# A change to a kernel

A Trainium2 kernel in Tile. Each change is traced through the code before it is run; then its result is given, and at the end why.

## The inputs

From the reference program:

~~~python
D_MODEL = 1024
BATCH = 1
SEQ = 256
DEPTH = 2
RWKV_HEADS = 8
RWKV_HEAD_DIM = 64
RWKV_WIDTH = RWKV_HEADS * RWKV_HEAD_DIM
DECAY_LORA = 64
AAA_LORA = 64
GATE_LORA = 128
RWKV_GN_EPS = 64e-5
RWKV_COLS = 3 * RWKV_WIDTH + DECAY_LORA + AAA_LORA + GATE_LORA
CONF_WIDTH = 256
CONF_CONV_WIDTH = 31
CONF_COLS = 2 * CONF_WIDTH
SHORT_WIDTH = 256
SHORT_CONV_WIDTH = 3
SHORT_COLS = 3 * SHORT_WIDTH
N_BRANCHES = 3
GATE_COLS = N_BRANCHES * D_MODEL
IN_COLS = RWKV_COLS + CONF_COLS + SHORT_COLS + GATE_COLS
D_FF = 2816
N_EXPERTS = 8
TOP_K = 2
EXPERT_FF = 2816
MOE_BLOCK = 256
LN_EPS = 1e-5
kernel_name = "hybrid_rwkv7_conformer_shortconv_moe_deepnorm"
~~~

The reference program's inputs, by name, type and shape:

~~~text
x: float32 [1, 256, 1024]
w_in: float32 [2, 1024, 6144]
rwkv_mu: float32 [2, 1792]
rwkv_w0: float32 [2, 512]
rwkv_w2: float32 [2, 64, 512]
rwkv_a0: float32 [2, 512]
rwkv_a2: float32 [2, 64, 512]
rwkv_g2: float32 [2, 128, 512]
rwkv_k_k: float32 [2, 512]
rwkv_k_a: float32 [2, 512]
rwkv_r_k: float32 [2, 8, 64]
rwkv_ln_g: float32 [2, 512]
rwkv_ln_b: float32 [2, 512]
rwkv_w_o: float32 [2, 512, 1024]
conf_dw: float32 [2, 31, 256]
conf_dw_b: float32 [2, 256]
conf_ln_g: float32 [2, 256]
conf_ln_b: float32 [2, 256]
conf_w_o: float32 [2, 256, 1024]
short_dw: float32 [2, 3, 256]
short_w_o: float32 [2, 256, 1024]
w_out: float32 [2, 1024, 1024]
ln1_g: float32 [2, 1024]
ln1_b: float32 [2, 1024]
ffn_w_gate: float32 [1, 1024, 2816]
ffn_w_up: float32 [1, 1024, 2816]
ffn_w_down: float32 [1, 2816, 1024]
moe_router: float32 [1, 1024, 8]
moe_w_gate: float32 [1, 8, 1024, 2816]
moe_w_up: float32 [1, 8, 1024, 2816]
moe_w_down: float32 [1, 8, 2816, 1024]
ln2_g: float32 [2, 1024]
ln2_b: float32 [2, 1024]
~~~

## The kernel

This version passes the check below. Parts that the changes do not touch are left out, as marked.

~~~python
import math
from contextlib import ExitStack
import numpy as np
import concourse.bass as bass
import concourse.bacc as bacc
import concourse.tile as tile
from concourse import mybir
from concourse.bass_utils import run_bass_kernel_spmd
F32 = mybir.dt.float32
F32R = mybir.dt.float32r
U32 = mybir.dt.uint32
I32 = mybir.dt.int32
# ... lines 13 to 15 left out
PSUM = bass.MemoryType.PSUM
D = 1024
T = 256
DEPTH = 2
NH = 8
CH = 4
FF = 2816
NE = 8
NJ = FF // 256
# ... lines 25 to 49 left out
NPAR = _n
def pack(inp):
# ... lines 52 to 54 left out
    def proj(w, pairs):
        for a, b in pairs:
            u = np.stack([w[:, c * 128:(c + 1) * 128].reshape(8, 128, 128) for c in (a, b)])
            units.append(u.transpose(2, 0, 1, 3).reshape(128, 2048))
    def outs(w, kt):
        n = 16 // kt
        u = w.reshape(kt, 128, 8 // n, n, 128).transpose(2, 1, 3, 0, 4)
        for g in range(8 // n):
            units.append(u[g].reshape(128, 2048))
    def rows(w):
        k = w.shape[0] // 256
        u = w.reshape(k, 2, 128, 1024).transpose(0, 2, 1, 3)
        for g in range(k):
            units.append(u[g].reshape(128, 2048))
    for l in range(DEPTH):
# ... lines 70 to 79 left out
        if l % 2 == 0:
# ... lines 81 to 84 left out
            for j in range(NJ):
                units.append(gu[2 * j].reshape(128, 2048))
                units.append(gu[2 * j + 1].reshape(128, 2048))
                units.append(dn[j].reshape(128, 2048))
        else:
            for e in range(NE):
# ... lines 91 to 94 left out
                for j in range(NJ):
                    units.append(gu[j, 0].reshape(128, 2048))
                    units.append(gu[j, 1].reshape(128, 2048))
                    units.append(dn[j].reshape(128, 2048))
# ... lines 99 to 101 left out
    par = np.empty((128, DEPTH, NPAR), np.float32)
    for l in range(DEPTH):
# ... lines 104 to 108 left out
        par[:, l, :] = np.concatenate(cols, axis=1)
    lora = np.stack([np.concatenate([np.concatenate([f["rwkv_w2"][l], f["rwkv_a2"][l]], axis=0),
# ... lines 111 to 113 left out
    arr = {
        "xtok": x.reshape(2, 128, D),
        "xT": x.T.reshape(8, 128, T).transpose(1, 0, 2),
        "wst": wst, "par": par, "lora": lora, "lnp": lnp, "router": router,
    }
    return {k: np.ascontiguousarray(v) for k, v in arr.items()}
class Net:
    A_TAGS = ("a", "Pi", "QR", "XV", "r", "k", "kk", "v", "RH")
    def __init__(self, ctx, tc, A, out, dbg=None, stop=None):
# ... lines 123 to 126 left out
        self.cst = ctx.enter_context(tc.tile_pool(name="cst", bufs=1))
        self.act = ctx.enter_context(tc.tile_pool(name="act", bufs=1))
        self.ring = ctx.enter_context(tc.tile_pool(name="ring", bufs=RING))
# ... lines 130 to 144 left out
    def fetch(self, src=None):
# ... lines 146 to 150 left out
        w = self.A["wst"][self.unit] if src is None else src
        if self.unit in CUT:
            for h in range(2):
                s = slice(h * 1024, (h + 1) * 1024)
# ... lines 155 to 159 left out
    def pick(self, pools, i):
        i %= sum(n for _, n in pools)
# ... lines 162 to 165 left out
    def split(self, src):
        pool = self.pick(self.hls, self.nhl)
        self.nhl += 1
        with ExitStack() as es:
# ... lines 170 to 173 left out
            self.nc.scalar.copy(hi, src)
            lo = pool.tile([128, 1024], F32R, name="lo")
            self.nc.vector.tensor_sub(lo, src, hi)
# ... lines 177 to 186 left out
    def after(self, n, ins):
        self.gates.append((self.nhl + n, ins))
# ... lines 189 to 194 left out
    def hilo(self, pool, src, shape, name, bufs=None):
        hi = pool.tile(shape, F32R, name=name + "h", bufs=bufs)
        lo = pool.tile(shape, F32R, name=name + "l", bufs=bufs)
        self.nc.scalar.copy(hi, src)
        self.nc.vector.tensor_sub(lo, src, hi)
        return hi, lo
    def constants(self):
        with self.tc.tile_pool(name="tmpc", bufs=1, side="right") as tp:
            self.constants_(tp)
    def constants_(self, tp):
# ... lines 205 to 207 left out
        self.ident = cst.tile([128, 128], F32, name="ident")
        nc.vector.tensor_scalar(self.ident, jp, 0.0, None, op0=OP.is_equal)
# ... lines 210 to 219 left out
        half = tp.tile([128, 1], F32, name="half")
        nc.vector.tensor_scalar(half, pf, 64.0, None, op0=OP.is_ge)
        sf = tp.tile([128, 1], F32, name="sf")
        self.stt(sf, half, -64.0, pf)
        mask = self.mc.tile([128, 128], F32, name="mask")
# ... lines 225 to 236 left out
        m1 = self.mc.tile([128, 64], F32, name="m1")
        m2 = self.mc.tile([128, 64], F32, name="m2")
        s2 = tp.tile([128, 1], F32, name="s2")
        t2 = tp.tile([128, 64], F32, name="t2")
        nc.vector.tensor_scalar(s2, sb, 2.0, None, op0=OP.is_ge)
        nc.vector.tensor_scalar(t2, tb, 2.0, None, op0=OP.is_ge)
        nc.vector.tensor_scalar(m2, t2, s2, None, op0=OP.is_gt)
        nc.vector.tensor_scalar(m1, tb, sb, None, op0=OP.is_gt)
        nc.vector.tensor_sub(m1, m1, m2)
        self.m1, self.m2 = m1, m2
        self.od = self.mc.tile([128, 1], F32, name="od")
        nc.vector.tensor_single_scalar(ci, si, 1, op=OP.bitwise_and)
        nc.vector.tensor_copy(self.od, ci)
        self.ev = self.mc.tile([128, 1], F32, name="ev")
        nc.vector.tensor_scalar(self.ev, self.od, -1.0, 1.0, op0=OP.mult, op1=OP.add)
        self.nev = self.mc.tile([128, 1], F32, name="nev")
        nc.vector.tensor_scalar(self.nev, self.ev, -1.0, None, op0=OP.mult)
        eyei = tp.tile([128, 256], I32, name="eyei")
        nc.gpsimd.iota(eyei, pattern=[[1, 16], [-1, 16]], base=0, channel_multiplier=0)
        self.eye = self.mc.tile([128, 16, 16], F32, name="eye")
        nc.vector.tensor_scalar(self.eye.rearrange("p a b -> p (a b)"), eyei, 0.0, None, op0=OP.is_equal)
        self.bd = self.mc.tile([128, 128], F32, name="bd")
        nc.vector.memset(self.bd, 0.0)
        nc.vector.memset(self.bd[0:64, 0:64], 1.0)
        nc.vector.memset(self.bd[64:128, 64:128], 1.0)
        self.bdm = self.mc.tile([128, 128], F32, name="bdm")
        nc.vector.tensor_scalar(self.bdm, self.bd, 1.0 / 64.0, None, op0=OP.mult)
        self.hs = self.mc.tile([128, 4, 8], F32, name="hs")
        nc.vector.memset(self.hs, 0.0)
        for i in range(4):
            for s in range(2):
                nc.vector.memset(self.hs[64 * s:64 * s + 64, i, 2 * i + s:2 * i + s + 1], 1.0)
        self.hsm = self.mc.tile([128, 4, 8], F32, name="hsm")
        nc.vector.tensor_scalar(self.hsm, self.hs, 1.0 / 64.0, None, op0=OP.mult)
        pt = self.pb()
        self.hsT = self.mc.tile([8, 4, 128], F32, name="hsT")
        for i in range(4):
            nc.tensor.transpose(pt[0:8, i * 128:(i + 1) * 128], self.hs[:, i, :], self.ident)
        nc.scalar.copy(self.hsT.rearrange("p a b -> p (a b)"), pt[0:8, :])
        self.onc = self.mc.tile([128, 128], F32, name="onc")
        nc.vector.memset(self.onc, 1.0 / 256.0)
# ... lines 278 to 286 stand in the diff
    def params(self):
        nc = self.nc
        self.par = self.mc.tile([128, DEPTH, NPAR], F32, name="par")
        nc.gpsimd.dma_start(self.par, self.A["par"])
        self.omu = self.mc.tile([128, DEPTH, 18], F32, name="omu")
        nc.vector.tensor_scalar(self.omu[:, :, 0:14], self.par[:, :, 0:14], -1.0, 1.0, op0=OP.mult, op1=OP.add)
        ka = PAR["k_a"][0]
        nc.vector.tensor_scalar(self.omu[:, :, 14:18], self.par[:, :, ka:ka + 4], -1.0, 1.0, op0=OP.mult, op1=OP.add)
    def p(self, l, name, i):
        c = PAR[name][0] + i
        return self.par[:, l, c:c + 1]
    def start(self):
        nc, A = self.nc, self.A
        raw = self.ring.tile([128, 2048], F32, name="raw")
        w = A["wst"][0]
        self.unit = 1
        with self.tc.tile_pool(name="xin", bufs=1) as xp:
            xf = xp.tile([128, 8, T], F32, name="xf")
            nc.sync.dma_start(raw[:, 0:1024], w[:, 0:1024])
            for g in range(2):
                nc.sync.dma_start(xf[:, 4 * g:4 * g + 4], A["xT"][:, 4 * g:4 * g + 4])
            nc.sync.dma_start(raw[:, 1024:2048], w[:, 1024:2048])
            self.first = [self.split(raw[:, 0:1024])]
            self.xTh = self.act.tile([128, 8, T], F32R, name="xTh")
            self.xTl = self.act.tile([128, 8, T], F32R, name="xTl")
            for g in range(2):
                s = slice(4 * g, 4 * g + 4)
                nc.scalar.copy(self.xTh[:, s], xf[:, s])
                nc.vector.tensor_sub(self.xTl[:, s], xf[:, s], self.xTh[:, s])
            self.first.append(self.split(raw[:, 1024:2048]))
    def proj(self, region, hl):
        hi, lo = hl
        for k in range(8):
            s = slice(k * 128, (k + 1) * 128)
            self.mm3(region, hi[:, s], lo[:, s], self.xTh[:, k], self.xTl[:, k], k == 0, k == 7)
    def proj2(self):
        ps = self.pa()
        first, self.first = self.first, None
        for c, hl in enumerate(first or self.halves()):
            self.proj(ps[:, c * 256:(c + 1) * 256], hl)
        return ps
    def proj2_steps(self):
        ps = self.pa()
        for c, hl in enumerate(self.halves()):
            self.proj(ps[:, c * 256:(c + 1) * 256], hl)
            yield
        return ps
    def mixer(self, l):
        nc, tc = self.nc, self.tc
        other = self.fill(l)
        def step(n=1):
            for _ in range(n):
                next(other, None)
        W, WA_ = self.rwb, self.rw
        def t4(name, dt=F32, bufs=None):
            return (WA_ if name in self.A_TAGS else W).tile([128, 4, T], dt, name=name, bufs=bufs)
        dst = {"r": t4("r"), "k": t4("k"), "v": t4("v")}
        wa = W.tile([128, T], F32, name="Ls")
        pg = W.tile([128, T], F32, name="Tm")
        def shifted(ps, ct):
            t = W.tile([128, T], F32, name="sh", bufs=2)
            nc.gpsimd.memset(t[:, 0:1], 0.0)
            nc.scalar.activation(t[:, 1:T], ps[:, 0:T - 1], AF.Copy, scale=self.p(l, "mu", ct))
            o = wa if ct == WA else pg if ct == PG else dst["rkv"[ct // 4]][:, ct % 4, :]
            self.stt(o, ps, self.omu[:, l, ct:ct + 1], t)
        a = t4("a")
        P = W.tile([128, 16, 65], F32, name="P")
        Pi = t4("Pi")
        g = t4("g")
        def lora_part():
            nc.scalar.activation(wa[0:64], wa[0:64], AF.Tanh)
            nc.scalar.activation(pg, pg, AF.Sigmoid)
            sig = t4("tmp", bufs=2)
            cs = t4("tmp", bufs=2)
# ... lines 361 to 368 stand in the diff
                                         bias=self.p(l, "a0", i + j))
                    nc.scalar.activation(sig[:, i + j], pss[1][:, j * T:(j + 1) * T], AF.Sigmoid,
                                         bias=self.p(l, "w0", i + j))
                    nc.vector.tensor_tensor_scan(cs[:, i + j], self.rst, sig[:, i + j], 0.0, OP.mult, OP.add)
            for i in range(0, 4, 2):
                ps = self.pb()
                for j in range(2):
                    nc.tensor.matmul(ps[:, j * T:(j + 1) * T],
                                     lhsT=lora[:, 512 + (i + j) * 128:512 + (i + j + 1) * 128],
                                     rhs=pg, start=True, stop=True)
                nc.scalar.copy(g[:, i:i + 2].rearrange("p a t -> p (a t)"), ps)
            nc.gpsimd.memset(P[:, :, 0:1], 1.0)
            csv = cs.rearrange("p a (c t) -> p (a c) t", t=64)
            nc.scalar.activation(P[:, :, 1:65], csv, AF.Exp, scale=-EDEC)
            nc.scalar.activation(Pi, cs, AF.Exp, scale=EDEC)
        for pair in PROJ_A:
            ps = self.proj2()
            if pair[0] == WA:
                lora = self.ring.tile([128, 2048], F32, name="raw")[:, 0:1024]
                nc.sync.dma_start(lora, self.A["lora"][l])
                if l == 0:
                    self.params()
                    self.constants()
            for c, ct in enumerate(pair):
                shifted(ps[:, c * T:(c + 1) * T], ct)
            if pair[0] == WA:
                lora_part()
        r, k, v = dst["r"], dst["k"], dst["v"]
        self.dump(f"r{l}", r)
        self.dump(f"k{l}", k)
        self.dump(f"v{l}", v)
        self.dump(f"g{l}", g)
        kk = t4("kk")
        sq = t4("tmp", bufs=2)
        for i in range(4):
            nc.vector.tensor_scalar(kk[:, i], k[:, i], self.p(l, "k_k", i), None, op0=OP.mult)
            nc.scalar.activation(sq[:, i], k[:, i], AF.Square, scale=self.p(l, "k_k", i))
        ps = self.pb()
        for i in range(4):
            nc.tensor.matmul(ps[0:8, 0:T], lhsT=self.hs[:, i], rhs=sq[:, i], start=i == 0, stop=i == 3)
        d2 = W.tile([8, T], F32, name="d2")
# ... lines 410 to 416 stand in the diff
            t = W.tile([128, T], F32, name="sh", bufs=2)
            nc.vector.tensor_scalar(t, a[:, i], self.p(l, "k_a", i), self.omu[:, l, 14 + i:15 + i],
                                    op0=OP.mult, op1=OP.add)
            nc.vector.tensor_mul(k[:, i], k[:, i], t)
        nc.vector.tensor_mul(a, a, kk)
        nc.vector.tensor_mul(a, a, Pi)
        av = a.rearrange("p a (c t) -> p a c t", t=64)
        for i in range(0, 4, 2):
            ps = self.pb()
# ... lines 426 to 437 stand in the diff
        PC = W.tile([128, 4, CH], F32, name="PC")
        nc.vector.tensor_copy(PC, Pv[:, :, :, 64])
# ... lines 440 to 456 stand in the diff
                nc.tensor.matmul(ps[:, j * T:(j + 1) * T], lhsT=self.bd, rhs=rr[:, i + j], start=True, stop=True)
# ... lines 458 to 487 stand in the diff
        self.stt(Ls, y[:, :, 0:16], self.nev, y[:, :, 16:32], OP.mult, OP.subtract)
        Tm = W.tile([128, 16, 16], F32, name="Tm")
        nc.vector.tensor_copy(Tm, self.eye)
        tmp = W.tile([128, 256], F32, name="tmpT")
        for t in range(1, 16):
            tv = tmp[:, 0:t * t].rearrange("p (s j) -> p s j", s=t)
            nc.vector.tensor_mul(tv, Ls[:, t:t + 1, 0:t].to_broadcast([128, t, t]),
                                 Tm[:, 0:t, 0:t].rearrange("p j s -> p s j"))
            nc.vector.tensor_reduce(Tm[:, t, 0:t], tv, axis=AX.X, op=OP.add)
        TT = WA_.tile([128, 16, 64], F32, name="r")
        TN = WA_.tile([128, 16, 64], F32, name="k")
        nc.gpsimd.memset(TT, 0.0)
        nc.gpsimd.memset(TN, 0.0)
        for dstT, view in ((TT, "p t s -> p t s"), (TN, "p t s -> p s t")):
            E = WA_.tile([128, 16, 2, 16], F32, name="RH")
            src = Tm if dstT is TT else Tm.rearrange("p t s -> p s t")
            nc.vector.tensor_scalar(E[:, :, 0], src, self.ev, None, op0=OP.mult)
            nc.vector.tensor_scalar(E[:, :, 1], src, self.od, None, op0=OP.mult)
            for q in range(4):
                s = slice(32 * q, 32 * q + 32)
                o = dstT[s, :, 32 * (q % 2):32 * (q % 2) + 32].rearrange("p s (b t) -> p t s b", b=2)
                self.inv = nc.vector.transpose(o, E[s].rearrange("p t b s -> p t (b s)"))
        self.dump(f"TT{l}", TT)
        LT = []
# ... lines 512 to 518 stand in the diff
        def behind(n):
            with tc.issue_after(last[-1].ins):
                step(n)
        def sysmm(lhsT, rhs):
            out = []
            for b in range(2):
                ps = self.pb()
                for n in range(8):
                    for s in (slice(0, 64), slice(64, 128)):
                        ins = nc.tensor.matmul(ps[s, n * 64:(n + 1) * 64], lhsT=lhsT[s, 8 * b + n],
                                               rhs=rhs[s, 8 * b + n], start=True, stop=True)
                out.append(ps.rearrange("p (n t) -> p n t", n=8))
            last.append(ins)
            return out
        U = W.tile([128, 16, 64], F32, name="tmp", bufs=2)
        for b, ps in enumerate(sysmm(LT[0], TN)):
            nc.scalar.copy(U[:, 8 * b:8 * b + 8], ps)
        behind(STEPS[0])
        p1 = sysmm(TT, U)
        behind(STEPS[0])
        p2 = sysmm(U, TT)
        behind(STEPS[0])
        for b in range(2):
            s = slice(8 * b, 8 * b + 8)
            nc.vector.tensor_sub(TN[:, s], TN[:, s], p1[b])
            nc.vector.tensor_sub(TT[:, s], TT[:, s], p2[b])
        U = W.tile([128, 16, 64], F32, name="tmp", bufs=2)
        for b, ps in enumerate(sysmm(LT[1], TN)):
            nc.scalar.copy(U[:, 8 * b:8 * b + 8], ps)
        behind(STEPS[0])
        p2 = sysmm(U, TT)
        behind(STEPS[0])
        for b in range(2):
# ... lines 552 to 608 stand in the diff
        self.dump(f"O{l}", O)
        fl = "p a t -> p (a t)"
        cen = t4("tmp", bufs=2)
        sq = t4("tmp", bufs=2)
        for i in range(0, 4, 2):
            ps = self.pb()
            for j in range(2):
                nc.tensor.matmul(ps[:, j * T:(j + 1) * T], lhsT=self.bdm, rhs=O[:, i + j], start=True, stop=True)
            nc.vector.tensor_sub(cen[:, i:i + 2].rearrange(fl), O[:, i:i + 2].rearrange(fl), ps)
            nc.scalar.activation(sq[:, i:i + 2], cen[:, i:i + 2], AF.Square)
        ps = self.pb()
        for i in range(4):
            nc.tensor.matmul(ps[0:8, 0:T], lhsT=self.hsm[:, i], rhs=sq[:, i], start=i == 0, stop=i == 3)
        rs = W.tile([8, T], F32, name="d2")
        nc.scalar.activation(rs, ps[0:8, 0:T], AF.Sqrt, bias=self.eps[0:8, 1:2])
        nc.vector.reciprocal(rs, rs)
        self.yah = t4("a", F32R)
        self.yal = t4("Pi", F32R)
        for i in range(0, 4, 2):
            s = slice(i, i + 2)
            ps = self.pb()
            for j in range(2):
                nc.tensor.matmul(ps[:, j * T:(j + 1) * T], lhsT=self.hsT[:, i + j], rhs=rs, start=True, stop=True)
            nc.vector.tensor_mul(cen[:, s].rearrange(fl), cen[:, s].rearrange(fl), ps)
            for j in range(i, i + 2):
                nc.vector.tensor_scalar(cen[:, j], cen[:, j], self.p(l, "ln_g", j), self.p(l, "ln_b", j),
                                        op0=OP.mult, op1=OP.add)
            nc.vector.tensor_add(cen[:, s], cen[:, s], bv[:, s])
            nc.vector.tensor_mul(cen[:, s], cen[:, s], g[:, s])
            nc.scalar.copy(self.yah[:, s], cen[:, s])
            nc.vector.tensor_sub(self.yal[:, s], cen[:, s], self.yah[:, s])
        self.dump(f"ya{l}", cen)
        self.x_old(l)
        step(1000)
    def x_old(self, l):
        self.xo = []
        for m, n in enumerate(("r", "k")):
            t = self.rw.tile([128, D], F32, name=n)
            self.nc.gpsimd.dma_start(t, (self.A["xtok"] if l == 0 else self.xsave)[m])
            self.xo.append(t)
    def fill(self, l):
# ... lines 650 to 652 left out
        with tc.tile_pool(name="fl", bufs=1) as W:
            u = W.tile([128, 2, T + 30], F32, name="u")
            nc.gpsimd.memset(u[:, :, 0:30], 0.0)
            for i, pair in enumerate(PROJ_B):
# ... lines 657 to 663 left out
            for i, pair in enumerate(PROJ_C):
                ps = yield from self.proj2_steps()
                if i < 2:
                    sg = W.tile([128, T], F32, name="sg", bufs=2)
                    nc.scalar.copy(sg, ps[:, 0:T])
# ... lines 669 to 707 left out
            for o, yh, yl in ((yc, self.ysh, self.ysl), (self.ybc, self.ych, self.ycl)):
                for hn, (hi, lo) in enumerate(self.halves()):
                    for n in range(0, 4, 2):
                        ps = self.pa()
                        for j in range(2):
                            for k in range(2):
                                s = slice(((n + j) * 2 + k) * 128, ((n + j) * 2 + k + 1) * 128)
# ... lines 715 to 717 left out
                        if o is self.ybc:
# ... lines 719 to 724 left out
    def merge(self, l):
        nc = self.nc
        mh = self.rw.tile([128, 8, T], F32R, name="QR")
        ml = self.rw.tile([128, 8, T], F32R, name="XV")
        for g in range(2):
            raw = self.fetch()
            for hn in range(2):
# ... lines 732 to 734 left out
                for j in range(2):
                    for k in range(4):
                        s = slice((j * 4 + k) * 128, (j * 4 + k + 1) * 128)
                        self.mm3(ps[:, j * T:(j + 1) * T], hi[:, s], lo[:, s], self.yah[:, k], self.yal[:, k],
                                 k == 0, k == 3)
                s = slice(n, n + 2)
                t = self.rw.tile([128, 2, T], F32, name="RH")
                nc.vector.tensor_mul(t, ps.rearrange("p (a t) -> p a t", a=2), self.ga[:, s])
                nc.vector.tensor_add(t, t, self.ybc[:, s])
                nc.scalar.copy(mh[:, s], t)
                nc.vector.tensor_sub(ml[:, s], t, mh[:, s])
        self.acc = [self.pb() for _ in range(4)]
# ... lines 747 to 754 left out
    def out_mm(self, lh, ll, hl, m, k, last, ns=(0, 1)):
        for n in ns:
            s = slice(n * 512, (n + 1) * 512)
# ... lines 758 to 765 left out
        row = self.A["lnp"][idx, j]
        self.nc.gpsimd.dma_start(t, bass.AP(tensor=row.tensor, offset=row.offset, ap=[[0, 128], [1, D]]))
    def norm(self, m, src, G, B, out=None):
        nc, cst = self.nc, self.cst
        x = self.xt[m]
        y = x if out is None else out
        st = cst.tile([128, 2, 6], F32, name="st", bufs=2)
        for n in range(2):
            s = slice(n * 512, (n + 1) * 512)
            if src is not None:
                self.stt(x[:, s], self.xo[m][:, s], ALPHA, src[n])
# ... lines 777 to 781 left out
        for n in range(2):
            s = slice(n * 512, (n + 1) * 512)
            self.stt(y[:, s], x[:, s], mv[:, 0:1], G[:, s], OP.subtract, OP.mult)
        nc.vector.reciprocal(rs, rs)
        for n in range(2):
            s = slice(n * 512, (n + 1) * 512)
            ins = self.stt(y[:, s], y[:, s], rs, B[:, s])
        return ins
    def to_T(self, m, dst=None):
        nc = self.nc
        if dst is None:
# ... lines 793 to 795 left out
            c = slice(m * 128, (m + 1) * 128)
            dst = self.xTh[:, :, c], self.xTl[:, :, c]
        ins = []
        for g in range(2):
            ps = self.pa()
            for j in range(4):
                k = 4 * g + j
                nc.tensor.transpose(ps[:, j * 128:(j + 1) * 128], self.xt[m][:, k * 128:(k + 1) * 128], self.ident)
            pv = ps.rearrange("p (a t) -> p a t", a=4)
            s = slice(4 * g, 4 * g + 4)
            if len(dst) == 1:
                ins.append((nc.scalar.copy, nc.vector.tensor_copy)[g](dst[0][:, s], pv))
                continue
            ins.append(nc.scalar.copy(dst[0][:, s], pv))
            nc.vector.tensor_sub(dst[1][:, s], pv, dst[0][:, s])
        return ins
    def ffn(self, l, W):
        nc = self.nc
        self.acc = None
        def down(m, j, hh, hl2, wd, ns=(0, 1)):
            for f in range(2):
                s = slice(m * 128, (m + 1) * 128)
                self.out_mm(hh[:, f, s], hl2[:, f, s], wd[f], m, 2 * j + f, 2 * NJ - 1, ns)
        todo = []
        for j in range(NJ):
            hh = W.tile([128, 2, T], F32R, name="hh", bufs=3)
            hl2 = W.tile([128, 2, T], F32R, name="hl2", bufs=3)
            for f in range(2):
# ... lines 824 to 827 left out
                nc.scalar.copy(hh[:, f], sg)
                nc.vector.tensor_sub(hl2[:, f], sg, hh[:, f])
            todo.append((j, hh, hl2, list(self.halves())))
            if self.acc is None:
                self.acc = [self.pb() for _ in range(4)]
# ... lines 833 to 841 left out
    def route_consts(self):
# ... lines 843 to 854 left out
        nc.vector.tensor_copy(self.identr, self.ident)
# ... lines 856 to 859 left out
        nc.vector.tensor_add(self.fold, self.ident[:, 0:64], self.ident[:, 64:128])
# ... lines 861 to 866 left out
        self.pos = C.tile([128, 2, NE], F32, name="pos")
# ... lines 868 to 873 left out
        ps = self.psr = self.pa()
# ... lines 875 to 878 left out
        nc, C, ps = self.nc, self.cst, self.psr
# ... lines 880 to 888 left out
    def places(self):
        nc = self.nc
        for m in range(2):
# ... lines 892 to 895 left out
            nc.vector.tensor_mul(self.pos[:, m], ps[:, 0:NE], self.sel[:, m])
    def weights(self, W):
        nc, C = self.nc, self.cst
        ps = self.pb()
# ... lines 900 to 916 left out
        self.dump("pos", self.pos)
        self.dump("wt", self.wt)
    def rank(self, cnt, W):
# ... lines 920 to 924 left out
        nc.vector.tensor_tensor(sq, key[:, None, :].to_broadcast([128, NE, NE]),
                                key[:, :, None].to_broadcast([128, NE, NE]), op=OP.is_gt)
# ... lines 927 to 929 left out
        nc.vector.tensor_tensor(self.perm, rk[:, None, :].to_broadcast([128, NE, NE]),
                                self.io8[:, :, None].to_broadcast([128, NE, NE]), op=OP.is_equal)
        nc.vector.tensor_mul(sq, self.perm, self.io8[:, None, :].to_broadcast([128, NE, NE]))
        of = C.tile([128, NE], F32, name="of")
        nc.vector.tensor_reduce(of, sq, axis=AX.X, op=OP.add)
        self.order = C.tile([128, NE], I32, name="order")
        nc.vector.tensor_copy(self.order, of)
        self.permute(self.posr, self.pos, W)
# ... lines 938 to 947 left out
    def permute(self, out, src, W):
        nc = self.nc
        t = W.tile([128, 256], F32, name="fs", bufs=2)[:, 0:128].rearrange("p (m a b) -> p m a b", m=2, a=NE)
        for m in range(2):
            nc.vector.tensor_mul(t[:, m], self.perm, src[:, m, None, :].to_broadcast([128, NE, NE]))
        nc.vector.tensor_reduce(out, t, axis=AX.X, op=OP.add)
    def one_hots(self, big, small, W):
# ... lines 955 to 957 left out
        for m in range(2):
            if big is not None:
                pos = self.posr if big else self.pos
                ins.append(nc.vector.tensor_scalar(oh[:, m, 0:128], self.slot, pos[:, m, big:big + 1], None,
                                                   op0=OP.is_equal))
            if small is not None:
                ins.append(nc.vector.tensor_scalar(oh[:, m, 128:256], self.slot2, self.posr[:, m, small:small + 1],
                                                   None, op0=OP.is_equal))
        return oh, ins
    def gather(self, oh, big, small, W):
# ... lines 968 to 973 left out
        if small:
            xs = W.tile([128, 8, 128], F32R, name="xes", bufs=2)
        def mms(kp, pool):
            ps = pool()
            for kk in range(2):
                s = slice((2 * kp + kk) * 128, (2 * kp + kk + 1) * 128)
# ... lines 980 to 984 left out
        def parts(pv, kp):
            q = slice(2 * kp, 2 * kp + 2)
            if big:
                yield xh[:, q], xl[:, q], pv[:, :, 0:128]
            if small:
                yield xs[:, q, 0:64], xs[:, q, 64:128], pv[:, :, w - 64:w]
        def highs(pv, kp):
            for hi, _, src in parts(pv, kp):
                nc.scalar.copy(hi, src)
        def lows(pv, kp):
            return [nc.vector.tensor_sub(lo, src, hi) for hi, lo, src in parts(pv, kp)]
        return ((xh, xl) if big else None), (xs if small else None), mms, highs, lows
    def expert_unit(self, r, j, c):
# ... lines 998 to 1003 left out
        src = self.A["wst"][bass.ds(self.who[r] * (3 * NJ) + (self.base + 3 * j + c), 1)]
        return src.rearrange("a p c -> p (a c)")
    def moe(self, W):
        nc, tc = self.nc, self.tc
        acc = self.macc
        u, n = self.unit, sum(n for _, n in self.rings)
# ... lines 1010 to 1015 left out
        steps = [streams[0].pop(0) for _ in range(2)]
        while streams[0] or streams[1]:
            for st in (streams[1], streams[0]):
                if st:
                    steps.append(st.pop(0))
# ... lines 1021 to 1027 left out
        def at(lag, fn):
            nonlocal seq
            seq += 1
            later.append((now + lag, seq, fn))
# ... lines 1032 to 1039 left out
        def turn(r, lag):
            oh, c = ohs[r]
            def mm():
# ... lines 1043 to 1045 left out
                def cp():
                    oht[r] = W.tile([128, T], F32R, name="oht", bufs=4)
                    nc.scalar.copy(oht[r], ps[:, 0:T])
                at(4, cp)
            at(lag, mm)
        def coming(big, small, lag, gap):
            def go():
                oh, _ = self.one_hots(big, small, W)
                xb, xs, mms, highs, lows = self.gather(oh, big is not None, small is not None, W)
                if big is not None:
                    xe[big], ohs[big] = xb, (oh, 0)
                if small is not None:
                    xe[small], ohs[small] = xs, (oh, 128)
                for kp in range(4):
                    def pe(kp=kp):
                        pv = mms(kp, self.pb)
                        at(4, lambda: highs(pv, kp))
                        at(4, lambda: lows(pv, kp))
                    at(1 + gap * kp, pe)
                for i, r in enumerate((big, small)):
                    if r is not None:
                        turn(r, 4 * gap + 2 + 2 * i)
            at(lag, go)
        def hidden_big(r, j, ps):
# ... lines 1070 to 1072 left out
            def turned():
                pt = self.pa()
                for f in range(2):
                    nc.tensor.transpose(pt[:, f * 128:(f + 1) * 128], sg[:, f * 128:(f + 1) * 128], self.ident)
                pv = pt[:, 0:256].rearrange("p (a t) -> p a t", a=2)
                def split():
                    hh = W.tile([128, 2, 128], F32R, name="hh", bufs=2)
                    hl = W.tile([128, 2, 128], F32R, name="hl2", bufs=2)
                    nc.scalar.copy(hh, pv)
                    nc.vector.tensor_sub(hl, pv, hh)
                    hid[r, j] = hh, hl
                at(3, split)
            at(1, turned)
        def hidden_small(r, j, ps):
            gu = W.tile([128, 512], F32, name="gu")
            nc.scalar.copy(gu, ps)
# ... lines 1089 to 1092 left out
            pv = pt[:, 0:256].rearrange("p (a t) -> p a t", a=4)
            def act():
                sg = W.tile([128, 2, 64], F32, name="fs", bufs=2)
                nc.scalar.activation(sg, pv[:, 0:2], AF.Silu)
                nc.vector.tensor_mul(sg, sg, pv[:, 2:4])
                def split():
                    hh = W.tile([128, 2, 128], F32R, name="hh", bufs=2)
                    nc.scalar.copy(hh[:, :, 0:64], sg)
                    nc.vector.tensor_sub(hh[:, :, 64:128], sg, hh[:, :, 0:64])
                    hid[r, j] = (hh,)
                at(2, split)
            at(3, act)
        def scatter(r, quick=False):
            y = Y.pop(r)
            d = 0 if quick else 1
            def half(n):
                s = slice(n * 512, (n + 1) * 512)
                yh = W.tile([128, 512], F32R, name="yh", bufs=2)
                yl = W.tile([128, 512], F32R, name="yl", bufs=2)
                nc.scalar.copy(yh, y[n])
                nc.vector.tensor_sub(yl, y[n], yh)
                def mm(m):
# ... lines 1115 to 1117 left out
                    at(d, lambda: self.stt(acc[:, m, s], ps, self.wtr[:, m, r:r + 1], acc[:, m, s]))
                for m in range(2):
                    at(d * (1 + 2 * m), lambda m=m: mm(m))
            at(4 * d, lambda: half(0))
            at(6 * d, lambda: half(1))
        def product(kind, rj, i, hl):
# ... lines 1124 to 1126 left out
            if kind == 0:
# ... lines 1128 to 1130 left out
                for kk in range(2):
                    k, s = 2 * i + kk, slice(kk * 512, (kk + 1) * 512)
# ... lines 1133 to 1136 left out
                if i == 3:
                    del gps[rj]
                    at(4, lambda: (hidden_big if big else hidden_small)(r, j, ps))
            else:
# ... lines 1141 to 1146 left out
                for n in range(2):
                    s = slice(n * 512, (n + 1) * 512)
# ... lines 1149 to 1159 left out
        xe[0], _, mms, highs, lows = self.gather(oh, True, False, W)
        ohs[0] = oh, 0
        for kp in range(4):
            pv = mms(kp, self.pa)
            highs(pv, kp)
            ins += lows(pv, kp)
        self.after(SPLITS[1], ins[SPLITS[4]])
        with tc.manual_schedule(engines={E.PE, E.DVE, E.Activation, E.SP}):
            raw = None
            for now, (kind, rj, i) in enumerate(halves):
# ... lines 1170 to 1174 left out
                if now == 0:
                    at(1, lambda: self.weights(W))
                    for m in range(2):
                        at(3, lambda m=m: nc.scalar.mul(acc[:, m], self.xt[m], ALPHA))
# ... lines 1179 to 1188 left out
    def spill(self, W, base, after):
# ... lines 1190 to 1192 left out
        pos = K.tile([128, 2, NE], F32, name="spos")
# ... lines 1194 to 1196 left out
        both = self.ring.tile([128, 2048], F32, name="raw")
# ... lines 1198 to 1203 left out
        ps, pt = self.pa(), self.pb()
        pr = self.psA.tile([128, 512], F32R, name="pa")
        with tc.If(most > 0):
            for m in range(2):
                nc.vector.tensor_sub(pos[:, m], self.pos[:, m], self.cap)
            nc.vector.tensor_copy(wt, self.wt)
            with tc.For_i(0, NE, 1) as e:
                nc.vector.memset(ya, 0.0)
                for m in range(2):
                    nc.vector.tensor_scalar(oh[:, m], self.slot, pos[:, m, 0:1], None, op0=OP.is_equal)
                for k in range(8):
                    for m in range(2):
                        s = slice(k * 128, (k + 1) * 128)
                        nc.tensor.matmul(ps[:, 0:128], lhsT=self.xkh[:, m, s], rhs=oh[:, m], start=m == 0, stop=False)
                        nc.tensor.matmul(ps[:, 0:128], lhsT=self.xkl[:, m, s], rhs=oh[:, m], start=False, stop=m == 1)
                    nc.scalar.copy(xe[:, k], ps[:, 0:128])
                for m in range(2):
                    nc.tensor.transpose(pr[:, m * 128:(m + 1) * 128], oh[:, m], self.identr)
                nc.scalar.copy(oht, pr[:, 0:T])
                for j in range(NJ):
                    for u in range(12):
                        src = wst[bass.ds(e * (3 * NJ) + (base + 3 * j + u // 4), 1)]
                        w = raw[u % 4]
                        nc.sync.dma_start(w, src[:, :, u % 4 * 512:(u % 4 + 1) * 512].rearrange("a p c -> p (a c)"))
# ... lines 1228 to 1231 left out
                    for f in range(2):
                        nc.tensor.transpose(pt[:, f * 128:(f + 1) * 128], sg[:, f * 128:(f + 1) * 128], self.ident)
                    nc.scalar.copy(h.rearrange("p f t -> p (f t)"), pt[:, 0:256])
# ... lines 1235 to 1238 left out
                for m in range(2):
                    for n in range(2):
                        s = slice(n * 512, (n + 1) * 512)
                        nc.tensor.matmul(pt, lhsT=oht[:, m * 128:(m + 1) * 128], rhs=ya[:, s], start=True, stop=True)
                        self.stt(self.macc[:, m, s], pt, wt[:, m, 0:1], self.macc[:, m, s])
                for t in (pos, wt):
# ... lines 1245 to 1247 left out
    def run(self):
        nc, tc = self.nc, self.tc
        self.mixc = ExitStack()
        self.mc = self.mixc.enter_context(tc.tile_pool(name="mixc", bufs=1))
# ... lines 1252 to 1254 left out
        for l in range(DEPTH):
            moe = l % 2
            rw = ExitStack()
            self.rw = W = rw.enter_context(tc.tile_pool(name=f"rw{l}", bufs=1, side="right", reuse_waits="tile"))
            with tc.tile_pool(name=f"rwb{l}", bufs=1, reuse_waits="tile") as self.rwb:
# ... lines 1260 to 1263 left out
            with tc.tile_pool(name=f"ring{l}", bufs=RING2, reuse_waits="tile") as R, \
                    tc.tile_pool(name=f"hl{l}", bufs=HL2, reuse_waits="tile") as H:
                self.rings.append((R, RING2))
                self.hls.append((H, HL2))
# ... lines 1268 to 1277 left out
                for m in range(2):
                    ins = self.norm(m, [self.acc[2 * m], self.acc[2 * m + 1]], G, B)
                    if moe:
                        xT.append(W.tile([128, 8, 128], F32, name=("a", "r")[m]))
# ... lines 1282 to 1289 left out
                        nc.scalar.copy(kh[:, m], self.xt[m])
# ... lines 1291 to 1303 left out
                with tc.tile_pool(name=f"ffn{l}", bufs=1, side="right", reuse_waits="tile") as W:
                    if not moe:
                        G, B = self.ln_rows(2 * l + 1, W)
                        self.ffn(l, W)
                        src = [[self.acc[2 * m], self.acc[2 * m + 1]] for m in range(2)]
                        for m in range(2):
                            ins = self.norm(m, src[m], G, B)
                            self.hold(m, ins, self.to_T(m), SPLITS[3])
                            nc.gpsimd.dma_start(self.xsave[m], self.xt[m])
                    else:
# ... lines 1314 to 1321 left out
                        def close():
                            for m in range(2):
                                self.norm(m, None, gb[:, 0], gb[:, 1], fin[:, m])
                                for n, q in enumerate((nc.sync, nc.scalar)):
                                    s = slice(n * 512, (n + 1) * 512)
# ... lines 1327 to 1332 left out
def kernel(**inputs):
# ... lines 1334 to 1336 left out
    for k, v in arrays.items():
        feed[f"in_{k}"] = v
        A[k] = nc.dram_tensor(f"in_{k}", v.shape, mybir.dt.from_np(v.dtype), kind="ExternalInput").ap()
# ... lines 1340 to 1345 left out
~~~

## The check

Each version is built for the chip and then run in the instruction-level simulator with its race detector on. The run must end, and the outputs must be finite and agree with the reference within bounds. A version can fail by a data race, a semaphore race, a deadlock, NaN or inf, wrong values, a read of memory that it has not written, or a refusal by the build. The simulator fills memory that was never written with NaN and refuses most reads of bytes that still belong to an earlier tile. Tile gives a tile its slot at its first write; tiles of one tag take their slots in the order in which the code first writes them, while other ready work may be reordered; a deadlock over slots is found when the kernel is built.

## Change 1, to the kernel above

~~~diff
--- before.py
+++ after.py
@@ -278,9 +278,7 @@
         self.rst = self.mc.tile([128, 256], F32, name="rst")
         nc.vector.memset(self.rst, 1.0)
         nc.vector.memset(self.rst.rearrange("p (c t) -> p c t", t=64)[:, :, 0:1], 0.0)
-        self.Sbd = [self.mc.tile([128, 4, 2, 64], F32, name=f"Sbd{i}") for i in range(2)]
-        for t in self.Sbd:
-            nc.vector.memset(t, 0.0)
+        self.Sbd = [self.mc.tile([128, 4, 64], F32, name=f"Sbd{i}") for i in range(2)]
         self.eps = cst.tile([128, 2], F32, name="eps")
         nc.vector.memset(self.eps[:, 0:1], LN_EPS)
         nc.vector.memset(self.eps[:, 1:2], GN_EPS)
@@ -361,8 +359,10 @@
             for i in range(0, 4, 2):
                 pss = self.pb(), self.pb()
                 for j in range(2):
-                    for ps, q in zip(pss, (slice(64, 128), slice(0, 64))):
-                        nc.tensor.matmul(ps[:, j * T:(j + 1) * T], lhsT=lora[q, (i + j) * 128:(i + j + 1) * 128],
+                    for n, s in ((0, 1), (1, 0), (0, 0), (1, 1)):
+                        q = slice(64 - 64 * n, 128 - 64 * n)
+                        col = (i + j) * 128 + 64 * s
+                        nc.tensor.matmul(pss[n][64 * s:64 * s + 64, j * T:(j + 1) * T], lhsT=lora[q, col:col + 64],
                                          rhs=wa[q], start=True, stop=True)
                 for j in range(2):
                     nc.scalar.activation(a[:, i + j], pss[0][:, j * T:(j + 1) * T], AF.Sigmoid,
@@ -410,7 +410,7 @@
         nc.vector.tensor_scalar(d2, ps[0:8, 0:T], 1e-24, None, op0=OP.max)
         nc.vector.reciprocal(d2, d2)
         QR = WA_.tile([128, 4, CH, 2, 64], F32, name="QR")
-        BK = [W.tile([128, 4, 2, 64], F32, name="BK", bufs=5) for _ in range(CH)]
+        BK = [W.tile([128, CH, 2, 64], F32, name="BK", bufs=5) for _ in range(4)]
         c4 = "p a (c t) -> p a c t"
         Pv = P.rearrange("p (a c) t -> p a c t", c=CH)
         for i in range(4):
@@ -426,12 +426,12 @@
             for j in range(2):
                 nc.tensor.matmul(ps[:, j * T:(j + 1) * T], lhsT=self.hsT[:, i + j], rhs=d2, start=True, stop=True)
             psv = ps.rearrange("p (a c t) -> p a c t", a=2, c=CH)
-            for c in range(CH):
-                nc.vector.tensor_mul(BK[c][:, i:i + 2, 1 - c % 2], av[:, i:i + 2, c], psv[:, :, c])
+            for j in range(2):
+                nc.vector.tensor_mul(BK[i + j][:, :, 1 - j], av[:, i + j], psv[:, j])
         kv = k.rearrange("p a (c t) -> p a c t", t=64)
         Piv = Pi.rearrange("p a (c t) -> p a c t", t=64)
-        for c in range(CH):
-            nc.vector.tensor_mul(BK[c][:, :, c % 2], kv[:, :, c], Piv[:, :, c])
+        for i in range(4):
+            nc.vector.tensor_mul(BK[i][:, :, i % 2], kv[:, i], Piv[:, i])
         for i in range(4):
             nc.vector.tensor_mul(QR[:, i, :, 0], kk.rearrange(c4, t=64)[:, i], Pv[:, i, :, 0:64])
             nc.vector.tensor_mul(QR[:, i, :, 1], r.rearrange(c4, t=64)[:, i], Pv[:, i, :, 1:65])
@@ -440,17 +440,21 @@
         rr = t4("tmp", bufs=2)
         for i in range(4):
             self.stt(rr[:, i], r[:, i], self.p(l, "r_k", i), k[:, i], OP.mult, OP.mult)
-        XV = WA_.tile([128, CH, NH, 64], F32, name="XV")
-        for c in range(CH):
-            e = c % 2
-            nc.gpsimd.memset(XV[64 - 64 * e:128 - 64 * e, c], 0.0)
+        XV = WA_.tile([128, CH, 2, 4, 64], F32, name="XV")
+        vf = v.rearrange("p a t -> p (a t)")
         for cp in range(2):
             ps = self.pb()
-            for i in range(4):
-                nc.tensor.transpose(ps[:, i * 128:(i + 1) * 128], v[:, i, cp * 128:(cp + 1) * 128], self.ident)
+            for i in (1, 3, 0, 2):
+                for b in range(2):
+                    at, col = i * T + (2 * cp + b) * 64, b * 256 + i // 2 * 128
+                    if i % 2:
+                        nc.tensor.transpose(ps[:, col:col + 128], vf[:, at - 64:at + 64], self.ident)
+                    else:
+                        nc.tensor.transpose(ps[0:64, col:col + 128], vf[:, at:at + 64], self.ident)
             for e in range(2):
-                s = slice(64 * e, 64 * e + 64)
-                nc.scalar.copy(XV[s, 2 * cp + e].rearrange("p h t -> p (h t)"), ps[s])
+                q = slice(64 * e, 64 * e + 64)
+                nc.scalar.copy(XV[q, 2 * cp:2 * cp + 2, e].rearrange("p c h t -> p c (h t)"),
+                               ps[q].rearrange("p (c x) -> p c x", c=2))
         for i in range(0, 4, 2):
             ps = self.pb()
             for j in range(2):
@@ -458,30 +462,31 @@
             nc.vector.tensor_mul(v[:, i:i + 2].rearrange("p a t -> p (a t)"), ps,
                                  v[:, i:i + 2].rearrange("p a t -> p (a t)"))
         bv = v
-        M = W.tile([128, 2, 2, NH, 128], F32, name="M")
-        for c in range(CH):
+        M = W.tile([128, 2, 16, 128], F32, name="M")
+        for i in range(4):
             pss = [self.pb() for _ in range(2)]
-            for i in range(4):
-                for hb, ps in enumerate(pss):
+            for c in range(CH):
+                for hb, b in ((0, 0), (1, 1), (0, 1), (1, 0)):
                     q = slice(64 * hb, 64 * hb + 64)
-                    nc.tensor.matmul(ps[:, i * 128:(i + 1) * 128], lhsT=BK[c][q, i].rearrange("p s t -> p (s t)"),
+                    nc.tensor.matmul(pss[hb][64 * b:64 * b + 64, c * 128:(c + 1) * 128], lhsT=BK[i][q, c, b],
                                      rhs=QR[q, i, c].rearrange("p s t -> p (s t)"), start=True, stop=True)
             for hb, ps in enumerate(pss):
-                nc.vector.tensor_mul(M[:, c % 2, c // 2, 4 * hb:4 * hb + 4], ps.rearrange("p (a t) -> p a t", a=4),
+                n = hb * 8 + i // 2 * 4
+                nc.vector.tensor_mul(M[:, i % 2, n:n + 4], ps.rearrange("p (a t) -> p a t", a=4),
                                      self.mask[:, None, :].to_broadcast([128, 4, 128]))
         BKt = []
-        for c in range(CH):
+        for i in range(4):
             ps = self.pb()
-            for i in range(4):
-                nc.tensor.transpose(ps[:, i * 128:(i + 1) * 128], BK[c][:, i].rearrange("p s t -> p (s t)"), self.ident)
-            BKt.append(W.tile([128, NH, 64], F32, name="BK", bufs=5))
-            nc.scalar.copy(BKt[c].rearrange("p h t -> p (h t)"), ps)
+            for c in range(CH):
+                nc.tensor.transpose(ps[:, c * 128:(c + 1) * 128], BK[i][:, c].rearrange("p s t -> p (s t)"), self.ident)
+            BKt.append(W.tile([128, CH, 2, 64], F32, name="BK", bufs=5))
+            nc.scalar.copy(BKt[i].rearrange("p c s t -> p (c s t)"), ps)
         self.dump(f"M{l}", M)
         step(STEPS[3])
         y = WA_.tile([128, 16, 32], F32, name="kk")
         for q in range(4):
             par = 1 if q < 2 else 0
-            src = M[32 * q:32 * q + 32, par].rearrange("p c h t -> p (c h) t")
+            src = M[32 * q:32 * q + 32, par]
             src = src[:, :, 32 * (q % 2):32 * (q % 2) + 32].rearrange("p s (b t) -> p t s b", b=2)
             nc.vector.transpose(y[32 * q:32 * q + 32], src)
         Ls = W.tile([128, 16, 16], F32, name="Ls")
@@ -512,7 +517,7 @@
         for n, m in (("a", self.m1), ("Pi", self.m2)):
             Lt = WA_.tile([128, 16, 64], F32, name=n)
             for s, par in ((slice(0, 64), 1), (slice(64, 128), 0)):
-                nc.gpsimd.tensor_mul(Lt[s], M[s, par, :, :, 0:64].rearrange("p c h t -> p (c h) t"),
+                nc.gpsimd.tensor_mul(Lt[s], M[s, par, :, 0:64],
                                      m[s, None, :].to_broadcast([64, 16, 64]))
             LT.append(Lt)
         last = []
@@ -552,57 +557,63 @@
             s = slice(8 * b, 8 * b + 8)
             nc.vector.tensor_sub(TT[:, s], TT[:, s], p2[b])
         self.dump(f"GT{l}", TT)
+        def at(x, c):
+            return x % 2 * 8 + x // 2 * 4 + c
         O = t4("P")
         S = None
+        half = slice(0, 64), slice(64, 128)
         for c in range(CH):
-            cp, e = divmod(c, 2)
-            xs = slice(64 - 64 * e, 128 - 64 * e)
             ps = self.pb()
-            for h in range(NH):
-                i, s = divmod(h, 2)
-                nc.tensor.matmul(ps[xs, h * 64:(h + 1) * 64], lhsT=M[:, e, cp, 4 * s + i, 0:64], rhs=XV[:, c, h],
-                                 start=h == 0, stop=c == 0 and h == 7, skip_group_check=True)
+            for x in range(4):
+                for e in range(2):
+                    nc.tensor.matmul(ps[half[1 - e], x * 64:(x + 1) * 64], lhsT=M[half[e], e, at(x, c), 0:64],
+                                     rhs=XV[half[e], c, e, x], start=x == 0, stop=c == 0 and x == 3,
+                                     skip_group_check=True)
             if c:
-                for i in range(4):
-                    nc.tensor.matmul(ps[xs, i * 128:(i + 1) * 128], lhsT=QR[:, i, c, 0],
-                                     rhs=S[:, i].rearrange("p s t -> p (s t)"), start=False, stop=i == 3,
-                                     skip_group_check=True)
-            RH = WA_.tile([128, NH, 64], F32, name="RH")
-            nc.scalar.mul(RH[xs].rearrange("p h t -> p (h t)"), ps[xs], -1.0)
+                for a2 in range(2):
+                    for e, hb in ((1, 0), (0, 1), (0, 0), (1, 1)):
+                        i, x = 2 * a2 + e, 2 * a2 + hb
+                        nc.tensor.matmul(ps[half[1 - e], x * 64:(x + 1) * 64], lhsT=QR[half[hb], i, c, 0],
+                                         rhs=S[half[hb], i], start=False, stop=a2 == 1 and hb == e, skip_group_check=True)
+            RH = WA_.tile([128, 4, 64], F32, name="RH")
+            nc.scalar.mul(RH.rearrange("p h t -> p (h t)"), ps[:, 0:256], -1.0)
             ps = self.pb()
-            for h in range(NH):
-                n = cp * NH + 4 * (h % 2) + h // 2
-                nc.tensor.matmul(ps[xs, h * 64:(h + 1) * 64], lhsT=TT[xs, n], rhs=RH[xs, h], start=True, stop=True)
-            nc.scalar.copy(XV[xs, c].rearrange("p h t -> p (h t)"), ps[xs])
+            for x in range(4):
+                for e in range(2):
+                    q = half[1 - e]
+                    nc.tensor.matmul(ps[q, x * 64:(x + 1) * 64], lhsT=TT[q, at(x, c)], rhs=RH[q, x],
+                                     start=True, stop=True)
+            for e in range(2):
+                q = half[1 - e]
+                nc.scalar.copy(XV[q, c, e].rearrange("p h t -> p (h t)"), ps[q, 0:256])
             step(STEPS[1])
             Sn = None
             if c + 1 < CH:
                 ps = self.pb()
-                for h in range(NH):
-                    i, s = divmod(h, 2)
-                    nc.tensor.matmul(ps[64 * s:64 * s + 64, i * 64:(i + 1) * 64], lhsT=BKt[c][:, h], rhs=XV[:, c, h],
-                                     start=True, stop=True)
+                for i in range(4):
+                    for s in range(2):
+                        nc.tensor.matmul(ps[half[s], i * 64:(i + 1) * 64], lhsT=BKt[i][:, c, s],
+                                         rhs=XV[:, c, i % 2, i // 2 * 2 + s], start=True, stop=True)
                 Sn = self.Sbd[c % 2]
                 pv = ps[:, 0:256].rearrange("p (a t) -> p a t", a=4)
-                for s in range(2):
-                    q = slice(64 * s, 64 * s + 64)
-                    pc = PC[q, :, c:c + 1].to_broadcast([64, 4, 64])
-                    if S is None:
-                        nc.vector.tensor_mul(Sn[q, :, s], pv[q], pc)
-                    else:
-                        nc.vector.tensor_add(Sn[q, :, s], pv[q], S[q, :, s])
-                        nc.vector.tensor_mul(Sn[q, :, s], Sn[q, :, s], pc)
+                pc = PC[:, :, c:c + 1].to_broadcast([128, 4, 64])
+                if S is None:
+                    nc.vector.tensor_mul(Sn, pv, pc)
+                else:
+                    nc.vector.tensor_add(Sn, pv, S)
+                    nc.vector.tensor_mul(Sn, Sn, pc)
             ps = self.pb()
             for i in range(4):
                 for s in range(2):
-                    h = 2 * i + s
-                    nc.tensor.matmul(ps[64 * s:64 * s + 64, i * 64:(i + 1) * 64], lhsT=XV[:, c, h],
-                                     rhs=M[:, e, cp, 4 * s + i, 64:128], start=i == 0, stop=c == 0 and i == 3,
+                    x = i // 2 * 2 + s
+                    nc.tensor.matmul(ps[half[s], i * 64:(i + 1) * 64], lhsT=XV[:, c, i % 2, x],
+                                     rhs=M[:, i % 2, at(x, c), 64:128], start=i == 0, stop=c == 0 and i == 3,
                                      skip_group_check=True)
             if c:
                 for i in range(4):
-                    nc.tensor.matmul(ps[:, i * 64:(i + 1) * 64], lhsT=S[:, i].rearrange("p s t -> p (s t)"),
-                                     rhs=QR[:, i, c, 1], start=False, stop=i == 3, skip_group_check=True)
+                    for s in range(2):
+                        nc.tensor.matmul(ps[half[s], i * 64:(i + 1) * 64], lhsT=S[half[s], i],
+                                         rhs=QR[half[s], i, c, 1], start=False, stop=i == 3, skip_group_check=True)
             nc.scalar.copy(O[:, :, c * 64:(c + 1) * 64], ps[:, 0:256].rearrange("p (a t) -> p a t", a=4))
             S = Sn
             step(STEPS[2])
~~~

### Trace

1. Hunks in order.
- `Sbd`: shape [128,4,2,64] becomes [128,4,64], and its memsets go.
- LoRA: each product becomes four 64×64-tile matmuls into `pss[0]`, `pss[1]`.
- `BK`: indexed by pair i, shape [128,CH,2,64], tag "BK", bufs=5, 4 tiles.
- `BK` writes: slots chosen by parity of i.
- `XV`: [128,CH,2,4,64], memsets go, new transposes of `vf` into one bank.
- `M`: [128,2,16,128], matmuls into two banks, `BKt` per pair.
- `y` and `Lt`: read `M[.., par]` directly.
- Chunk loop: new `at`, matmuls on partition halves, `RH` [128,4,64], `Sn` written whole.

2. Sizes and slots. `XV` holds 4·2·4·64 = 2048 values per partition, equal to 4·8·64 before. `M` holds 4096 before and after. `RH` and `Sbd` halve. `BK` and `BKt` stay 512 values. `BKt[0]` takes the fifth slot; `BKt[1]` needs the slot of `BK[0]`, whose readers (M matmuls, transposes of i=0) come earlier in the code. No cycle forms.

3. LoRA. n=0 gives q=64:128 into `pss[0]`; n=1 gives q=0:64 into `pss[1]`, the old pairing. Each bank is written from one row tile only, s=0 and s=1 cover partitions 0:64 and 64:128, and each matmul is its own group. Columns `col:col+64` land on output partitions 64s onward, the same values as before.

4. `BK` writes. In the loop, i is 0 or 2, so j is the parity of i+j. `BK[i+j][:, :, 1 - j]` takes the a-term, `BK[i][:, :, i % 2]` the k-term. Both slots are written for all four tiles; shapes are [128,4,64] on each operand, with one PSUM input.

5. V transposes. cp=0, i=1, b=0: at=256, col=0, source `vf[:,192:320]`, so output partitions 64:128 hold chunk 0 of pair 1 and partitions 0:64 hold scrap. i=0, b=0 follows with `ps[0:64, 0:128]` from `vf[:,0:64]` and overwrites the scrap. Last trip, cp=1, i=3, b=1: at=960, source 896:1024, col=384, in bounds. The Trainium skill, page "PSUM — Partial Sum Buffer", states that matmuls start and complete in program order, so even pairs land after odd ones. All read 128 source partitions, one row tile. `XV[half[e], c, e, x]` is then V of head-half x%2 of pair 2(x//2)+e. The other half of each `XV[:, c, e]` is first written by `nc.scalar.copy(XV[q, c, e]...)` with q=half[1-e], before the full-partition reads. The first matmul reads only `XV[half[e], c, e, x]`, so the lost memset leaves no unwritten read.

6. `M`. `pss[hb]` is written only from rows q=half[hb]; b picks the output half. n = hb·8 + (i//2)·4, and `at(x,c)` with x=2(i//2)+hb gives hb·8 + (i//2)·4 + c: they agree. Over i=0..3 and hb=0,1 all 16 entries of both parities are written. For parity e, partitions half[e] hold the k-term and half[1-e] the a-term, so `par=1` on 0:64 and `par=0` on 64:128 still select the a-term for `y` and `Lt`. `self.mask` is partly left out and unchanged.

7. `Sbd`. c=0: S is None, `tensor_mul(Sn, pv, pc)` writes all of `Sbd[0]`; `pv` is fully written, s=0,1 and i=0..3. c=1 writes `Sbd[1]` from `pv` and S; c=2 writes `Sbd[0]` from `Sbd[1]`. Every read follows a full write. `BKt[i][:, c, s]` has slot b on partitions half[b], so k on half[i%2], matching V on half[e] in `XV`.

8. First group of the chunk loop, c=0. x=0, e=0: rows 0:64, output partitions 64:128, start. x=0, e=1: rows 64:128, output 0:64, start. Two row tiles share a bank here. Are the quadrants shared? e=0 always writes quadrants 2,3 and e=1 quadrants 0,1, so they are disjoint. Each start clears only its own quadrants; x=1..3 find bits clear and overwrite. The `TT` group has rows q and output q, again disjoint by quadrant. The O group: `S[half[s], i]` rows half[s] into output half[s], added behind full 128-row matmuls; S[k,v] as lhsT gives v×t, as required.

9. The state term, c=1, a2=0, run by hand:
- (e,hb)=(1,0): i=1, x=0, rows 0:64, output 0:64, columns 0:64.
- (0,1): i=0, x=1, rows 64:128, output 64:128, columns 64:128.
- (0,0): i=0, x=0, rows 0:64, output 64:128, columns 0:64.
- (1,1): i=1, x=1, rows 64:128, output 0:64, columns 64:128.
The values match step 5's head mapping and the bits are set, so each adds. Do two row tiles write one bank × quadrant? The second writes quadrants 2,3 from rows 64:128 and the third, next in the queue, writes quadrants 2,3 of the same `ps` from rows 0:64. Quadrants 0,1 are written from rows 64:128 by the last matmul before (x=3, e=1), then directly from rows 0:64 by (1,0). With a2=1 the pattern repeats, (1,1) of a2=0 then (1,0) of a2=1 on output 0:64. The same holds at c=2 and c=3.

10. What orders these? They are all TensorE instructions into one tile, with no other engine between and no semaphore in the lines. The Trainium skill, page "PSUM — Partial Sum Buffer", says different row tiles cannot access one bank at the same time, software must synchronise them, and two such writes of one tiling mode into one bank × quadrant raise the collision error. The page "TensorE: Matmul & The Clock Gate" adds that matmuls in different row groups run concurrently, starting a few ns apart, so program order of start and end does not keep them from overlapping. The removed code used `QR[:, i, c, 0]` on all 128 rows with a block-diagonal S, one row tile. The LoRA and `M` hunks give each row tile its own bank; this block does not. `skip_group_check=True` concerns accumulation groups by its name; its reach is not printed. The columns of the neighbouring pairs in step 9 are disjoint, which does not separate them, since the rule goes by bank and quadrant.

11. Remaining places. `RH` is read from `ps[:, 0:256]`, fully written at c=0 by both halves. The O copy reads 256 written columns. Output partitions 0 and 64 and operand starts 0 and 64 are legal tile positions; lhsT and rhs start together in every new matmul.

12. Weighing. Indices, coverage, slots and accumulation bits all close. The one open fault is step 9: from chunk c=1 of layer 0, consecutive matmuls from row tiles 0:64 and 64:128 write the same bank and quadrants with queue order only. It is present on every schedule. Whether the detector reports row-tile overlap is not certain; if it orders all TensorE writes by queue, the values are right and the version passes. The forecast is a PSUM bank conflict reported as a data race, with a refusal by the build as the lesser alternative.

Verdict before the run: it fails with a data race (chance of passing: 36 in 100).

### Result

The version failed with a data race.

~~~text
PsumBankConflict: PSUM bank conflict (core 0): PE WRITE(pb_1903) and the earlier PE WRITE(pb_1903) both use PSUM bank 6, partitions 0-31, and nothing orders them: the earlier instruction is PE instruction #1196 and engine PE is only synchronized with PE instructions through #1156. PSUM collision: two Tensor Engine matmuls from different row tiles (stationary operands at SBUF partitions 64 and 0, tiling mode 64x64) write the same PSUM bank quadrant (partitions 0-63 and 0-63) without ordering. The PE array runs different row tiles of one tiling mode concurrently; on trn2 this is NRT error 1004 (PSUM_COLLISION) at 4 or more fp32 columns per matmul and silently wrong sums at 1-2 columns.
Prior Instruction I-1911 :  PE Matmult out=[dt.float32@pb_1903_set+192:[[512, 64], [1, 64]]] in=[dt.float32@XV_786_set+132032:[[2048, 64], [1, 64]], dt.float32@M_817_set+265856:[[4096, 64], [1, 64]]] start_tensor_calc=False stop_tensor_calc=False tile_size=(64, 64) tile_position=(64, 0) 
Current Instruction I-1912 :  PE Matmult wait:S[DVE_49]>=280 out=[dt.float32@pb_1903_set:[[512, 64], [1, 64]]] in=[dt.float32@Sbd0_257_set+64:[[256, 64], [1, 64]], dt.float32@QR_738_set+640:[[2048, 64], [1, 64]]] start_tensor_calc=False stop_tensor_calc=False tile_size=(64, 64) tile_position=(0, 0) 
~~~

## Trying a fix

Step 9 found it. I-1911 is the x=3, e=1 product (M and XV, rows 64:128); I-1912 is the (1,0) state product (`S`, `QR`, rows 0:64). Both write partitions 0-63 of `pb_1903`, bank 6. Products with `hb != e` need their own bank.

~~~diff
--- before.py
+++ after.py
@@ -571,11 +571,20 @@
                                      skip_group_check=True)
             if c:
+                px = self.pb()
                 for a2 in range(2):
                     for e, hb in ((1, 0), (0, 1), (0, 0), (1, 1)):
                         i, x = 2 * a2 + e, 2 * a2 + hb
-                        nc.tensor.matmul(ps[half[1 - e], x * 64:(x + 1) * 64], lhsT=QR[half[hb], i, c, 0],
-                                         rhs=S[half[hb], i], start=False, stop=a2 == 1 and hb == e, skip_group_check=True)
+                        po = ps if hb == e else px
+                        nc.tensor.matmul(po[half[1 - e], x * 64:(x + 1) * 64], lhsT=QR[half[hb], i, c, 0],
+                                         rhs=S[half[hb], i], start=hb != e, stop=hb != e or a2 == 1,
+                                         skip_group_check=True)
             RH = WA_.tile([128, 4, 64], F32, name="RH")
             nc.scalar.mul(RH.rearrange("p h t -> p (h t)"), ps[:, 0:256], -1.0)
+            if c:
+                RHv = RH.rearrange("p (a s) t -> p a s t", s=2)
+                pxv = px[:, 0:256].rearrange("p (a s t) -> p a s t", a=2, s=2)
+                for hb in range(2):
+                    q = half[hb]
+                    nc.vector.tensor_sub(RHv[q, :, hb], RHv[q, :, hb], pxv[q, :, hb])
             ps = self.pb()
             for x in range(4):
~~~

In `ps` rows half[e] now write only half[1 - e]; in `px` rows half[hb] write only half[hb]. Each subtraction reads exactly the columns written and has one PSUM input. One more `pb` tile is live, but `p1` and `p2` already hold four together. The O group mixes full-row and half-row products in one bank, which differ in tiling mode; a report there is the main remaining risk, and a pass is more likely. Chance of passing: 82 in 100.

The patched version passed the check.

The pass confirms that a separate bank for the `hb != e` products closes the reported conflict, and that the extra `pb` tile fits. Both row tiles still write each of the two banks, but on different quadrants; nothing was run on a chip. The patch cures the fault and keeps the compact `Sbd`. It gives up accumulating the `hb != e` products in PSUM, adding a bank and two `tensor_sub` calls for each chunk with `c` above 0. The O group, which mixes full-row and half-row products, passed as it stands.

## Why change 1 failed

The rule, from the message and the Trainium skill, page "PSUM — Partial Sum Buffer": two row tiles of one tiling mode may not write one bank × quadrant unordered. At 4 or more fp32 columns it is error 1004. These products write 64, so a chip would be harmed (not run). Before the change, both the products of `M` with `XV` in the chunk loop and the state products took all 128 rows, one row tile, in the state products with the zeros of the block-diagonal `Sbd` selecting the head-half.

The trace in hindsight. Step 9 decided it: it named the very pair that was reported. Step 10 supplied the rule.

The result settles two doubts. The detector does report row-tile overlap (step 12), and `skip_group_check=True`, whose reach step 10 left open, does not silence that report. Step 6 rested on the partly left-out `self.mask`. Two details are wrong and change nothing: in step 1 each LoRA product becomes two matmuls, four for each `j`, and in step 5 the trip with i=3 is not the last, since the loop runs `(1, 3, 0, 2)`; it is the one with the highest source columns, so the bound holds. The other pairs in step 9, such as (0,1) then (0,0), belong to the same fault; the message names one pair only. The patched version has none of them in one bank.

To carry over. When a 128-row matmul is split into 64-row halves, list for each TensorE matmul its operand rows and its output bank × quadrant, and compare it with all earlier ones that nothing orders before it, not only with its neighbour, and across the preceding loop too. Two different row tiles of one tiling mode may not write one bank × quadrant on queue order alone, even at disjoint columns.
